# A change to a kernel

A Trainium2 kernel in Tile. Each change is traced through the code before it is run; then its result is given, and at the end why.

## The inputs

From the reference program:

~~~python
D_MODEL = 1024
BATCH = 1
SEQ = 1024
DEPTH = 1
DEC_BATCH = 8
DEC_SEQ = 8
PAST_LEN = 8192
PAGE_SIZE = 128
HEAD_DIM = 64
N_RET_HEADS = 8
RET_WIDTH = N_RET_HEADS * HEAD_DIM
N_SWA_HEADS = 8
N_SWA_KV = 2
SWA_GROUP = N_SWA_HEADS // N_SWA_KV
SWA_WIDTH = N_SWA_HEADS * HEAD_DIM
SWA_KV_WIDTH = N_SWA_KV * HEAD_DIM
MIX_WIDTH = RET_WIDTH + SWA_WIDTH
IN_WIDTH = 4 * RET_WIDTH + SWA_WIDTH + 2 * SWA_KV_WIDTH
D_FF = 4 * D_MODEL
WINDOW = 128
RET_CHUNK = 128
EPS = 1e-6
NEG_INF = -1e30
kernel_name = "hymba_retention_swa_sink_decode_step"
_drawn_inputs = setup_inputs
def setup_inputs(seed: int = 0) -> dict:
    key = jax.random.key(seed)
    ks = jax.random.split(key, 14)
    wb = min(WINDOW, PAST_LEN)
    f32 = jnp.float32
    return {
        "x_prompt": jax.random.normal(ks[0], (BATCH, SEQ, D_MODEL), f32),
        "x_sample": jax.random.normal(ks[1], (DEC_BATCH, DEC_SEQ, D_MODEL), f32),
        "state_ret": 0.5 * jax.random.normal(ks[2], (DEC_BATCH, N_RET_HEADS, HEAD_DIM, HEAD_DIM), f32),
        "cache_swa_k": jax.random.normal(ks[3], (DEC_BATCH, wb, N_SWA_KV, HEAD_DIM), f32),
        "cache_swa_v": jax.random.normal(ks[4], (DEC_BATCH, wb, N_SWA_KV, HEAD_DIM), f32),
        "norm_mix_gain": 1.0 + 0.02 * jax.random.normal(ks[5], (D_MODEL,), f32),
        "w_in": jax.random.normal(ks[6], (D_MODEL, IN_WIDTH), f32) * D_MODEL ** -0.5,
        "q_norm_gain": 1.0 + 0.02 * jax.random.normal(ks[7], (HEAD_DIM,), f32),
        "k_norm_gain": 1.0 + 0.02 * jax.random.normal(ks[8], (HEAD_DIM,), f32),
        "attn_sinks": jax.random.normal(ks[9], (N_SWA_HEADS,), f32),
        "w_out": jax.random.normal(ks[10], (MIX_WIDTH, D_MODEL), f32) * MIX_WIDTH ** -0.5,
        "norm_ffn_gain": 1.0 + 0.02 * jax.random.normal(ks[11], (D_MODEL,), f32),
        "w_up": jax.random.normal(ks[12], (D_MODEL, D_FF), f32) * D_MODEL ** -0.5,
        "w_down": jax.random.normal(ks[13], (D_FF, D_MODEL), f32) * D_FF ** -0.5,
    }
def setup_inputs(seed=0):
    import zlib
    import numpy as np
    out = dict(_drawn_inputs(seed))
    spreads = {}
    factors = {'q_norm_gain': 8.0, 'k_norm_gain': 2.961, 'norm_ffn_gain': 3.255, 'attn_sinks': 8.0}
    for name, (base, spread) in spreads.items():
        noise = np.random.default_rng([zlib.crc32(name.encode()), seed]).standard_normal(out[name].shape)
        drawn = base * np.exp(spread * noise) if base else spread * noise
        out[name] = __import__('jax').numpy.asarray(drawn.astype(out[name].dtype))
    for name, factor in factors.items():
        out[name] = (out[name] * factor).astype(out[name].dtype)
    return out
~~~

## The kernel

This version passes the check below. Parts that the changes do not touch are left out, as marked.

~~~python
from contextlib import ExitStack
from itertools import chain
import numpy as np
import concourse.bass as bass
import concourse.tile as tile
from concourse import mybir
from concourse._compat import with_exitstack
F32 = mybir.dt.float32
F32R = mybir.dt.float32r
AF = mybir.ActivationFunctionType
ALU = mybir.AluOpType
AX = mybir.AxisListType
PSUM = bass.MemoryType.PSUM
DRAM = bass.MemoryType.DRAM
TC_KW = {"schedule_with_timeline_sim": True}
P = 128
WARM = 18
T = 1088
NB = 8
Q = 272
CH = ((0, 384), (384, 384), (768, 320))
EPS = 1e-6
def tok_tile(t):
    off = 960 if t == 8 else t * 128
    c = min(off // 384, 2)
    return off, c, off - CH[c][0]
@with_exitstack
def hymba_layer(ctx: ExitStack, tc: tile.TileContext, a: dict, o: dict):
    nc = tc.nc
    const = ctx.enter_context(tc.tile_pool(name="const", bufs=1))
    front = ExitStack()
    slots = front.enter_context(tc.tile_pool(name="slots", bufs=1))
    proj = ExitStack()
    hn0x = ExitStack()
    hnp = {1: proj.enter_context(tc.tile_pool(name="hn1", bufs=1, side="right", reuse_waits="tile"))}
    ring = proj.enter_context(tc.tile_pool(name="ring", bufs=2, side="right", reuse_waits="tile"))
    hnp[2] = proj.enter_context(tc.tile_pool(name="hn2", bufs=1, side="right", reuse_waits="tile"))
    hnp[0] = hn0x.enter_context(tc.tile_pool(name="hn0", bufs=1, side="right", reuse_waits="tile"))
    scratch = ctx.enter_context(tc.tile_pool(name="scratch", bufs=1, space=DRAM))
    def slot(i, dt, name):
        return slots.tile([P, 3072], dt, tag=f"s{i}", name=name)
    def slot3(i, dt, name, cw):
        return slot(i, dt, name)[:, : 8 * cw].rearrange("p (k n) -> p k n", k=8)
    def hn_tile(x, c, cw):
        t_ = hnp[c].tile([P, 8 * cw], F32R, tag=f"hn{x}{c}", name=f"hn{x}{c}")
        return t_.rearrange("p (k n) -> p k n", k=8)
    def cload(name):
        t_ = const.tile(list(a[name].shape), F32, name="c_" + name)
        nc.sync.dma_start(t_, a[name])
        return t_
    def wload(src, kk, name, lo_eng="p", parts=2, after=()):
        hi = ring.tile([P, 2048], F32R, tag="whi", name=name + "_hi")
        lo = ring.tile([P, 2048], F32R, tag="wlo", name=name + "_lo")
        n = 2048 // parts
        after = list(after)
        for h in range(2):
            raw = ring.tile([P, 1024], F32, tag="raw", name=f"{name}_raw{h}", bufs=3)
# ... lines 58 to 68 left out
    ones = const.tile([P, 64], F32, name="ones")
    nc.vector.memset(ones, 1.0)
    warm = const.tile([P, 1], F32, name="warm")
# ... lines 72 to 74 left out
    def load_x(c, k, n):
        c0, cw = CH[c]
        nc.sync.dma_start(
            xs[c][:, k : k + n, :],
            a["xT"][:, 8 * c0 + k * cw : 8 * c0 + (k + n) * cw].rearrange("p (k n) -> p k n", k=n),
        )
# ... lines 81 to 90 left out
    mhalf = const.tile([P, 1], F32, name="mhalf")
    nc.vector.memset(mhalf, -0.5)
    nsinks = const.tile([P, 9], F32, name="nsinks")
    nc.vector.tensor_scalar_mul(nsinks, sinks, -1.0)
    qg8 = const.tile([P, 1], F32, name="qg8")
    nc.vector.tensor_scalar_mul(qg8, qkg[:, 0:1], 0.125)
    halves2 = const.tile([P, 2], F32, name="halves2")
# ... lines 98 to 101 left out
    nt = attn.enter_context(tc.tile_pool(name="nt", bufs=3))
    qr_d = scratch.tile([P, 4, T], F32, name="qr_d")
    kr_d = scratch.tile([P, 4, T], F32, name="kr_d")
    r_d = scratch.tile([T], F32, name="r_d")
    g_d = scratch.tile([P, 4, T], F32, name="g_d")
    ms_hi_d = scratch.tile([P, 4, T], F32, name="ms_hi_d")
    ms_lo_d = scratch.tile([P, 4, T], F32, name="ms_lo_d")
    y_d = scratch.tile([P, 4, 4, 2, Q], F32, name="y_d")
    wd_d = {f: scratch.tile([P, 2, 512], F32, name=f"wd_d{f}") for f in range(2, 6)}
    u_d = [scratch.tile([P, 2, 2, 7, Q], F32, name=f"u_d{g}") for g in range(8)]
    def rsqrt_inplace(ap, n):
        nc.gpsimd.tensor_tensor(ap, ap, mhalf.broadcast_to([P, n]), ALU.pow)
    def split_scaled(src, gain, hi, lo):
        nc.scalar.activation(hi, src, AF.Copy, scale=gain)
        nc.vector.scalar_tensor_tensor(lo, src, gain, hi.bitcast(F32), ALU.mult, ALU.subtract)
    def square_sum(acc, src, k, nm):
        cw = src.shape[-1]
        if k == 0:
            nc.scalar.activation(acc, src, AF.Square)
        else:
            sq = nt.tile([P, 512], F32, tag="ntmp", name=f"sq{nm}_{k}")
            nc.scalar.activation(sq[:, :cw], src, AF.Square)
            nc.vector.tensor_tensor(acc, acc, sq[:, :cw], ALU.add)
    def col_sums(out, src, rhs):
        for q in range(0, 128, 32):
            nc.tensor.matmul(out[q : q + 32], src[:, q : q + 32], rhs, start=True, stop=True)
    def inv_rms(acc, offs, rst, nm):
        n = len(offs)
        ps = psB.tile([P, 512], F32, tag="t2", name="psr" + nm)
        for i, r in enumerate(offs):
            col_sums(ps[:, i : i + 1], acc[:, r : r + 128], ones[:, 0:1])
        nc.vector.tensor_scalar(rst, ps[:, :n], 1.0 / 1024.0, EPS, ALU.mult, ALU.add)
        rsqrt_inplace(rst, n)
    def spread(rst, rsb):
        nc.sync.dma_start(r_d[0:1024].rearrange("(t p) -> p t", p=128), rst[:, :8])
        nc.sync.dma_start(r_d[1024:1088].rearrange("(p t) -> p t", t=1), rst[64:128, 8:9])
        nc.sync.dma_start(rsb, r_d.unsqueeze(0).broadcast_to([P, T]))
    OFFS = ((0, 128, 256), (0, 128, 256), (0, 128, 192))
    def mm3(ps, lh, ll, rh, rl, first, last, more=False):
        nc.tensor.matmul(ps, lh, rh, start=first, stop=False, skip_group_check=more)
        nc.tensor.matmul(ps, ll, rh, start=False, stop=False, skip_group_check=more)
        return nc.tensor.matmul(ps, lh, rl, start=False, stop=last, skip_group_check=more)
    psA = front.enter_context(tc.tile_pool(name="psA", bufs=3, space=PSUM))
    psB = front.enter_context(tc.tile_pool(name="psB", bufs=2, space=PSUM))
    wps = psB.tile([P, 512], F32, tag="t3", name="wps", bufs=1)
# ... lines 147 to 150 left out
    def bank(name):
        pool, tag, n = banks[turn[0] % 8]
        turn[0] += 1
        return pool.tile([P, 512], F32, tag=tag, bufs=n, name=name)
    hn = [tuple(hn_tile(x, c, CH[c][1]) for x in "hl") for c in (2, 1, 0)][::-1]
    rst = const.tile([P, 9], F32, name="rst")
    rsb = nt.tile([P, T], F32, tag="rsb", name="rsb", bufs=1)
    def squares_of(c):
        c0, cw = CH[c]
        for k in range(8):
            square_sum(rsb[:, c0 : c0 + cw], xs[c][:, k, :], k, f"m{c}")
# ... lines 162 to 167 left out
    def proj_tok(t, w, ps):
        _, c, r = tok_tile(t)
        hi, lo = hn[c]
        for k in range(8):
            lh, ll = hi[:, k, r : r + 128], lo[:, k, r : r + 128]
            mm3(ps[:, :256], lh, ll, w[0][:, k, :], w[1][:, k, :], k == 0, k == 7)
        return ps
    sp = attn.enter_context(tc.tile_pool(name="swa", bufs=2))
    def proj_feat(w, j, c, ps):
        cw = CH[c][1]
        for k in range(8):
            lh, ll = (w[i][:, k, j * 128 : j * 128 + 128] for i in range(2))
            mm3(ps[:, :cw], lh, ll, hn[c][0][:, k, :], hn[c][1][:, k, :], k == 0, k == 7)
        return ps
# ... lines 182 to 186 left out
    q8 = sp.tile([P, 8, 4, 8], F32, tag="q8", name="q8", bufs=1)
    nc.vector.memset(q8s, 0.0)
    slopes = sp.tile([P, 8], F32, tag="slopes", name="slopes", bufs=1)
    for h in range(8):
        nc.gpsimd.memset(slopes[:, h : h + 1], -(2.0 ** -(h + 1)))
    dtab = sp.tile([P, 256], F32, tag="dtab", name="dtab", bufs=1)
    nslope = sp.tile([P, 1], F32, tag="nslope", name="nslope", bufs=1)
    for d_, s_ in ((dtab, "dtab"), (nslope, "nslope")):
        nc.sync.dma_start(d_, a[s_])
    k8 = sp.tile([P, 192], F32, tag="k8", name="k8", bufs=1)
    v8 = sp.tile([64, 128], F32, tag="v8", name="v8", bufs=1)
    rq = sp.tile([P, 8, 2, 4], F32, tag="rq", name="rq", bufs=1)
    nsl = sp.tile([P, 8, 2, 4], F32, tag="nsl", name="nsl", bufs=1)
    def inv_rms_q(c):
        t_ = slice(3 * c, min(3 * c + 3, 8))
        n = t_.stop - t_.start
        rt8 = rst[:, t_].unsqueeze(2).broadcast_to([P, n, 8])
        rqf, nslf = (v[:, t_].rearrange("p t h j -> p t (h j)") for v in (rq, nsl))
        nc.vector.tensor_tensor(rqf, rqf, rt8, ALU.mult)
        nc.vector.tensor_tensor(rqf, rqf, rt8, ALU.mult)
        nc.vector.tensor_scalar(rqf, rqf, 1.0 / 64.0, EPS, ALU.mult, ALU.add)
        rsqrt_inplace(rq[:, t_].rearrange("p t h j -> p (t h j)"), 8 * n)
        nc.vector.tensor_tensor(rqf, rqf, rt8, ALU.mult)
        nc.vector.reciprocal(nslf, rqf)
        nc.vector.tensor_tensor(nslf, nslf, slopes.unsqueeze(1).broadcast_to([P, n, 8]), ALU.mult)
    def proj_q(blk, w):
        for c, (c0, cw) in enumerate(CH):
            for jj in range(2):
                j = 2 * blk + jj
                ps = proj_feat(w, jj, c, bank("psq"))
                sq = nt.tile([P, 512], F32, tag="ntmp", name="sqq")
# ... lines 218 to 231 left out
                pr = psB.tile([P, 512], F32, tag="t2", name="prq")
# ... lines 233 to 244 left out
    kl2 = [sl8[:, 2048:3072], sp.tile([P, 1024], F32R, tag="kl", name="kl", bufs=1)]
# ... lines 246 to 250 left out
    for t in range(9):
        off, c, r0 = tok_tile(t)
        rt = rst[:, t : t + 1]
        ps = proj_tok(t, w, psA.tile([P, 512], F32, tag="mm", name="pst"))
        sq = sp.tile([P, 128], F32, tag="hsq", name="hsq")
        nc.scalar.activation(sq, ps[:, :128], AF.Square, scale=rt)
        r = sp.tile([P, 2], F32, tag="hr", name="hr")
# ... lines 258 to 261 left out
        kn = sp.tile([P, 128], F32, tag="kn", name="kn")
# ... lines 263 to 266 left out
        pt = psB.tile([P, 512], F32, tag="t2", name="ptk")[:, :128]
# ... lines 268 to 288 left out
    def softmax(s, n, sk, nsk, nm, scale=None):
        mx = sp.tile([P, 4], F32, tag="mx", name="mx" + nm)
# ... lines 291 to 294 left out
        es = sp.tile([P, 4], F32, tag="es", name="es" + nm)
        nc.vector.tensor_tensor(es, sk, mx, ALU.add)
        ss = sp.tile([P, 4], F32, tag="ss", name="ss" + nm)
# ... lines 298 to 306 left out
    def transposed(s, j0, n, nm):
        pp = psB.tile([P, 512], F32, tag="t2", name="pp" + nm)
        for g in range(4):
            nc.tensor.transpose(pp[:n, g * 128 : g * 128 + 128], s[:, g, j0 : j0 + n], ident)
        return pp
    def mix_store(mh, ml, t0, n):
        for d_, m_ in ((ms_hi_d, mh), (ms_lo_d, ml)):
            nc.sync.dma_start(d_[:, :, t0 : t0 + n], m_[:, : 4 * n].bitcast(F32).rearrange("p (g n) -> p g n", g=4))
    def swa_block(c):
        pts = []
        mh = sp.tile([P, 512], F32R, tag="mh", name=f"mh{c}")
        ml = sp.tile([P, 512], F32R, tag="ml", name=f"ml{c}")
        k0 = max(c - 1, 0) * 128
        n = 128 if c == 0 else 256
        for kv in range(2):
# ... lines 322 to 324 left out
            qx = sp.tile([P, 4, 128], F32R, tag="qx", name="qx" + nm)
# ... lines 326 to 328 left out
            st = sp.tile([P, 4, 256], F32, tag="s", name="s" + nm, bufs=3)
            s = st[:, :, 256 - n :]
            for gg in range(2):
                ps = psB.tile([P, 512], F32, tag="t1", name="sc" + nm)
# ... lines 333 to 341 left out
            pt = sp.tile([P, 2, 512], F32, tag="pt", name="pt" + nm)
# ... lines 343 to 349 left out
        po = psB.tile([P, 512], F32, tag="t3", bufs=1, name=f"po{c}")
        first = None
# ... lines 352 to 370 left out
    pr = psB.tile([P, 512], F32, tag="t2", name="prq8")
# ... lines 372 to 374 left out
    rq8 = sp.tile([P, 8], F32, tag="rq8", name="rq8", bufs=1)
    nsl8 = sp.tile([P, 4], F32, tag="nsl8", name="nsl8", bufs=1)
# ... lines 377 to 393 left out
    s8 = sp.tile([P, 4, 256], F32, tag="s", name="s8", bufs=3)[:, :, :192]
    for tt in range(2):
        ps = psB.tile([P, 512], F32, tag="t1", name="sc8")
# ... lines 397 to 415 left out
    for h, n in ((0, 128), (1, 64)):
        pp = transposed(s8, h * 128, n, "s")
        pt = nt.tile([P, 512], F32, tag="ntmp", name=f"pt8{h}")
        nc.vector.tensor_copy(pt[:n], pp[:n])
        ptv.append(pt.rearrange("p (t b k r) -> p t b k r", t=4, b=2, k=2))
    po8 = psB.tile([P, 512], F32, tag="t3", bufs=1, name="po8")
# ... lines 422 to 429 left out
    mh = sp.tile([P, 512], F32R, tag="mh", name="mhs")
    ml = sp.tile([P, 512], F32R, tag="ml", name="mls")
# ... lines 432 to 436 left out
    for blk in range(4):
        w = wload(a["w_in"][3 + blk], 8, f"wqk{blk}")
        dst = qr_d if blk < 2 else kr_d
        for j in range(2):
            m = (blk % 2) * 2 + j
            for c, (c0, cw) in enumerate(CH):
                ps = proj_feat(w, j, c, psA.tile([P, 512], F32, tag="mm", name="psf"))
                st = sp.tile([P, 384], F32, tag="qkst", name="qkst")
                nc.vector.tensor_tensor(st[:, :cw], ps[:, :cw], rsb[:, c0 : c0 + cw], ALU.mult)
                nc.sync.dma_start(dst[:, m, c0 : c0 + cw], st[:, :cw])
    for blk in range(2):
        w = wload(a["w_in"][7 + blk], 8, f"wg{blk}")
        for j in range(2):
            for c, (c0, cw) in enumerate(CH):
                ps = proj_feat(w, j, c, psA.tile([P, 512], F32, tag="mm", name="psg"))
                st = sp.tile([P, 384], F32, tag="qkst", name="gst")[:, :cw]
# ... lines 453 to 457 left out
    rp = ret.enter_context(tc.tile_pool(name="ret", bufs=2, reuse_waits="tile"))
    for tag, n in (("gt", 4), ("osq", 1), ("kd", 1)):
        for i in range(n):
            rp.tile([P, 512], F32, tag=tag, name=f"{tag}_", bufs=n)
    last_load = [None]
    def ret_load(t, homes):
        off = tok_tile(t)[0]
        qt, kt = (
            pl.tile([P, 4, 128], F32, tag=n + "8" * (t == 8), name=f"{n}{t}", bufs=bufs)
            for n, (pl, bufs) in zip(("qt", "kt"), homes)
        )
        nc.sync.dma_start(qt, qr_d[:, :, off : off + 128])
        nc.sync.dma_start(kt, kr_d[:, :, off : off + 128])
        gt = rp.tile([P, 4, 128], F32, tag="gt", name=f"gt{t}", bufs=4)
        last_load[0] = nc.sync.dma_start(gt, g_d[:, :, off : off + 128])
        return qt, kt, gt
    loaded8 = ret_load(8, ((rp, 1), (rp, 1)))
    w_v = [wload(a["w_in"][9 + i], 4, f"wv{i}") for i in range(2)]
    decs = rp.tile([P, 48], F32, tag="decs", name="decs", bufs=1)
# ... lines 477 to 482 left out
    mixtok8 = rp.tile([P, 512], F32, tag="mixtok8", name="mixtok8", bufs=1)
    state = None
    states = [rp.tile([P, 4, 2, 64], F32, tag=f"state{i}", name=f"state{i}", bufs=1) for i in range(2)]
    for st_ in states:
        nc.gpsimd.memset(st_, 0.0)
    intra = rp.tile([P, 8, 128], F32, tag="intra", name="intra", bufs=1)
    qdec = rp.tile([P, 4, 128], F32, tag="qdec", name="qdec", bufs=1)
# ... lines 490 to 502 left out
    for i in range(3):
        rp.tile([P, 512], F32, tag="rpt", name="rpt_", bufs=3)
    rv = ret.enter_context(tc.tile_pool(name="retv", bufs=2, reuse_waits="tile"))
    for tag, n in (("vt", 5), ("mt", 2), ("qd", 1)):
        for i in range(n):
            rv.tile([P, 512], F32, tag=tag, name=f"{tag}_", bufs=n)
    vts = {}
    def value_block(t):
        vt = vts[t] = vt8 if t == 8 else rv.tile([P, 512], F32, tag="vt", name=f"vtr{t}", bufs=5)
        _, c, r = tok_tile(t)
        ps = psA.tile([P, 512], F32, tag="mm", name="pst")
        for k in range(8):
            lh, ll = (x[:, k, r : r + 128] for x in hn[c])
            ins = mm3(ps, lh, ll, w_v[k // 4][0][:, k % 4, :], w_v[k // 4][1][:, k % 4, :], k == 0, k == 7)
        nc.scalar.activation(vt, ps, AF.Copy, scale=rst[:, t : t + 1])
        return ins.ins
    def scaled_keys(kt, dec, nm, tag="kd"):
        pk = psB.tile([P, 512], F32, tag="t2", name="pk" + nm)
        for p_ in range(4):
            ins = nc.tensor.transpose(pk[:, p_ * 128 : p_ * 128 + 128], kt[:, p_, :], ident)
        kd = (rv if tag == "mt" else rp).tile([P, 512], F32, tag=tag, name="kd" + nm, bufs=1 + (tag == "mt"))
        nc.vector.tensor_tensor(
            kd.rearrange("p (h d) -> p h d", h=8), pk.rearrange("p (h d) -> p h d", h=8),
            dec.unsqueeze(2).broadcast_to([P, 8, 64]), ALU.mult,
        )
        return kd, ins
    def head_norm(po, mt, rr, nm):
        nr = rr.stop - rr.start
        sq = rp.tile([P, 512], F32, tag="osq", name="osq" + nm, bufs=1)
        nc.scalar.activation(sq[rr], po[rr], AF.Square)
        r = rp.tile([P, 8], F32, tag="orr", name="orr" + nm)
        nc.vector.tensor_reduce(r[rr], sq[rr].rearrange("p (h d) -> p h d", h=8), AX.X, ALU.add)
        nc.vector.tensor_scalar(r[rr], r[rr], 1.0 / 64.0, EPS, ALU.mult, ALU.add)
        nc.gpsimd.tensor_tensor(r[rr], r[rr], mhalf[rr].broadcast_to([nr, 8]), ALU.pow)
        nc.vector.tensor_tensor(
            mt[rr].rearrange("p (h d) -> p h d", h=8), po[rr].rearrange("p (h d) -> p h d", h=8),
            r[rr].unsqueeze(2).broadcast_to([nr, 8, 64]), ALU.mult,
        )
    def retention_decode():
# ... lines 542 to 544 left out
        for hh in range(2):
            ps = psB.tile([P, 512], F32, tag="t1", name="rsr8")
# ... lines 547 to 552 left out
            pt = rp.tile([P, 4, 128], F32, tag="rpt", name="rptr8", bufs=3)
# ... lines 554 to 567 left out
        po = psB.tile([P, 512], F32, tag="t3", bufs=1, name="ror8")
# ... lines 569 to 573 left out
        pc = psB.tile([P, 512], F32, tag="t2", name="pcr8")
# ... lines 575 to 593 left out
        for p_ in range(4):
            pu = psB.tile([P, 512], F32, tag="t2", name="pur8")
# ... lines 596 to 612 left out
    def retention_block(t):
# ... lines 614 to 624 left out
        for i in range(2):
            ps = psB.tile([P, 512], F32, tag="t1", name="rs" + nm)
# ... lines 627 to 629 left out
            pt = rp.tile([P, 4, 128], F32, tag="rpt", name="rpt" + nm, bufs=3)
# ... lines 631 to 635 left out
        po = psB.tile([P, 512], F32, tag="t3", bufs=1, name="ro" + nm)
# ... lines 637 to 642 left out
        if t:
            qd = rv.tile([P, 4, 128], F32, tag="qd", name="qd" + nm, bufs=1)
# ... lines 645 to 650 left out
        pu = psB.tile([P, 512], F32, tag="t2", name="pu" + nm)
# ... lines 652 to 673 left out
        mt = rv.tile([P, 512], F32, tag="mt", name="mt" + nm)
        head_norm(po, mt, slice(0, 128), nm)
        return mt, gt
    def mix_block(t, mt, gt):
        off, c, r0 = tok_tile(t)
        d0 = 64 if t == 8 else 0
        pm = psB.tile([P, 512], F32, tag="t2", name="pm")
# ... lines 681 to 694 left out
    def pool(name, bufs=1, side=None, space=None):
        kw = {"space": space} if space else {}
        return tc.tile_pool(name=name, bufs=bufs, side=side, reuse_waits="tile", **kw)
    def halve(hi, lo, src, lo_eng):
        nc.scalar.copy(hi, src)
        lo_eng.tensor_tensor(lo, src, hi.bitcast(F32), ALU.subtract)
    def wsplit(src, tag, name, lo_eng):
        w = (mid if tag == "wb" else mw).tile([P, 2, 512], F32R, tag=tag, name=name, bufs=4)
        halve(w[:, 0, :], w[:, 1, :], src, lo_eng)
        return w
    def rawload(src, name, tag="raw", pl=None):
        if tag == "rawb":
            t_ = ope.tile([P, 4, Q], F32, tag="op" + ("6h", "2h", "2l", "5h", "5l", "6l", "1h", "1l")[kept[0] % 8], name=name)
            raw = t_.rearrange("p k n -> p (k n)")[:, :1024]
            kept[0] += 1
        else:
            raw = mw.tile([P, 1024], F32, tag=tag, name=name, bufs=3)
        nc.scalar.dma_start(raw, src)
        return raw
    mix, acc, fs, last_out = {}, {}, {}, [None]
    def mix_load(s, pl):
        for x, d_ in zip("hl", (ms_hi_d, ms_lo_d)):
            t_ = mix[s, "a" + x] = pl.tile([P, 4, 2, Q], F32R, tag="mixa" + x, name=f"mixa{x}{s}")
            nc.sync.dma_start(
                t_.bitcast(F32).rearrange("p k h n -> p k (h n)"), d_[:, :, 2 * Q * s : 2 * Q * s + 2 * Q]
            )
    def wo_pair(s, m, half):
        raw = mw.tile([P, 1024], F32, tag="raw", name=f"wo{half}{s}_{m}_raw", bufs=3)
        c0 = 512 * (half == "a")
        nc.sync.dma_start(
            raw.rearrange("p (m n) -> p m n", m=2), a["w_out"][m : m + 2, :, c0 : c0 + 512].rearrange("m p n -> p m n")
        )
        for i in range(2):
            yield wsplit(raw[:, i * 512 : i * 512 + 512], "wa", f"wo{half}{s}_{m + i}", nc.vector)
    def out_half(s, half, ps, h, w, first, last):
        for k in range(4):
            lh, ll = (w[:, i, k * 128 : k * 128 + 128] for i in range(2))
            mh, ml = (mix[s, half + x][:, k, h, :] for x in "hl")
            last_out[0] = mm3(ps, lh, ll, mh, ml, first and k == 0, last and k == 3)
    def residual(s, m, pss):
        y = om.tile([P, 2, Q], F32, tag="y", name=f"y{s}_{m}", bufs=2)
# ... lines 736 to 740 left out
        if m > 5 and s == 0:
            f = mx0.tile([P, 2, Q], F32, tag=f"f{m}", name=f"f{s}_{m}")
        else:
            f = om.tile([P, 2, Q], F32, tag=f"f{min(m, 4)}", name=f"f{s}_{m}", bufs=1 + m // 4)
        fs[s, m] = f
        nc.scalar.activation(f, y, AF.Copy, scale=g_ffn[:, m : m + 1])
        def squares():
            if m == 0:
                acc[s] = mw.tile([P, 2, Q], F32, tag="acc", name=f"acc{s}")
                nc.scalar.activation(acc[s], y, AF.Square)
            else:
                sq = om.tile([P, 2, Q], F32, tag="sq", name=f"sq{s}_{m}")
                nc.scalar.activation(sq, y, AF.Square)
                nc.vector.tensor_tensor(acc[s], acc[s], sq, ALU.add)
        return squares
    def out_parts(s, ms, half, psum, pss):
        for m in ms:
            if m % 2 == 0:
                gen = wo_pair(s, m, half)
            w = next(gen)
            for h in range(2):
                if half == "a":
                    pss[m, h] = psum()
                out_half(s, half, pss[m, h], h, w, half == "a", half == "r")
# ... lines 765 to 767 left out
        def put(i, src):
            halve(ops[i][s][0][:, kk, :], ops[i][s][1][:, kk, :], src, nc.vector)
# ... lines 770 to 783 left out
    def norm(s):
        ps = psM.tile([P, 512], F32, tag="b", name=f"psr{s}")
        for h in range(2):
            for i, r in enumerate((0, 128, 144)):
                col_sums(ps[:, 3 * h + i : 3 * h + i + 1], acc[s][:, h, r : r + 128], ones[:, 0:1])
        rf = (rst, nsinks)[s][:, 0:6]
        nc.vector.tensor_scalar(rf, ps[:, :6], 1.0 / 1024.0, EPS, ALU.mult, ALU.add)
        rsqrt_inplace(rf, 6)
    def norm_spread(s, ins):
        rf = (rst, nsinks)[s][:, 0:6]
        for h in range(2):
            pb = psM.tile([P, 512], F32, tag="b", name=f"psn{s}{h}")
            for i, (c0, n) in enumerate(((0, 128), (128, 128), (256, 16))):
                with tc.issue_after(ins.ins):
                    nc.tensor.matmul(
                        pb[:, c0 : c0 + n], rf[:, 3 * h + i : 3 * h + i + 1].broadcast_to([P, 128]), ident[:, 128 - n :],
                        start=True, stop=True,
                    )
            nc.scalar.copy(rsf[:, s, h, :], pb[:, :Q])
    def queued(ins, f, *args):
        with tc.issue_after(ins):
            return f(*args)
# ... lines 806 to 816 left out
    def split_space(views):
        qbh, qbl, kk = views
        for v in (qbh, qbl):
            nc.scalar.activation(
                v.rearrange("p (r n) -> p r n", r=2),
                qdec.rearrange("p q n -> p (q n)").unsqueeze(1).broadcast_to([P, 2, 512]), AF.Copy, scale=0.0,
            )
        qbh, qbl = (v.rearrange("p (q h n) -> p q h n", q=4, h=2) for v in (qbh, qbl))
        kh, kl = (kk[:, i : i + 512].rearrange("p (q n) -> p q n", q=4) for i in (0, 512))
        return qbh, qbl, kh, kl
    qbh, qbl, kh, kl = split_space([ring.tile([P, 1024], F32R, tag="raw", name=f"qk{i}", bufs=3) for i in range(3)])
    for i, x in enumerate("hl"):
        mix[0, "r" + x] = slot(6 + i, F32R, "mixr" + x)[:, : 8 * Q].rearrange("p (k h n) -> p k h n", k=4, h=2)
    held, mxr, mxrx = {}, None, ExitStack()
# ... lines 831 to 846 left out
        held[t] = retention_block(t)
# ... lines 848 to 850 left out
    mw = ctx.enter_context(pool("mw", side="right"))
    rsf = mw.tile([P, 2, 2, Q], F32, tag="rsf", name="rsf")
    ox = ExitStack()
    om = ox.enter_context(pool("o", side="right"))
    for x in "hl":
        mix[1, "r" + x] = om.tile([P, 4, 2, Q], F32R, tag="mixr" + x, name="mixr1" + x)
# ... lines 857 to 859 left out
    early = lambda: psA.tile([P, 512], F32, tag="mm", name="pso")[:, :Q]
# ... lines 861 to 890 left out
    PROD = (1, 2, 6, 5, 7, 4, 3)
    B11, B21, B22, T1, T2, T3, T4 = range(7)
    RIGHT = {1: B11, 2: B21, 3: B22, 4: T4, 5: T1, 6: T2, 7: T3}
    psM = ctx.enter_context(pool("psM", 8, space=PSUM))
    def bank(name):
        return psM.tile([P, 512], F32, tag="b", name=name)[:, :Q]
    opx = ExitStack()
    ops = [[None, None] for _ in range(7)]
    ope = ctx.enter_context(pool("ope", side="left"))
    kept = [0]
    def operand_tiles(s):
        opp = opx.enter_context(pool(f"ops{s}", side="left"))
        for n, i in enumerate(PROD):
            ops[RIGHT[i]][s] = [
                (ope if s == 0 and n < 4 else opp).tile([P, 4, Q], F32R, tag=f"op{i}{x}", name=f"op{RIGHT[i]}_{s}{x}")
                for x in "hl"
            ]
    def left(order, src, name, lo_eng, raw_tag="raw", raw_pool=None, s_tag="S", s_pool=None, tags=("wa", "wb"), raws=None, sums=None, stored=None):
# ... lines 909 to 913 left out
        def comb(i, p_, q_, op):
            t_ = have[i] = (s_pool or mid).tile([P, 512], F32, tag=s_tag, name=f"{name}_s{i}", bufs=10 if s_tag == "Sb" else 4)
            last_comb[name, i] = nc.gpsimd.tensor_tensor(t_, p_, q_, op).ins
        for n, i in enumerate(order):
# ... lines 918 to 922 left out
            if i == 3:
                comb(3, a12, have[6], ALU.subtract)
            if i == 1 and stored is not None:
                w = (mid if tags[0] == "wb" else mw).tile([P, 2, 512], F32R, tag=tags[0], name=f"{name}_w1", bufs=4)
                nc.sync.dma_start(w.bitcast(F32), stored)
                yield w
                continue
            yield wsplit(have[i], tags[n % len(tags)], f"{name}_w{i}", lo_eng)
    last_comb = {}
    late = lambda: bank("pso")
    operand_tiles(0)
# ... lines 934 to 941 left out
    for ms in ((0, 1), (2, 3), (4, 5), (6, 7)):
# ... lines 943 to 945 left out
        if ms == (6, 7):
            r0 = [rawload(a["w_up"][0][:, i * 1024 : i * 1024 + 1024], f"wu0_r{i + 1}") for i in range(2)]
            s56 = mw.tile([P, 1024], F32, tag="raw", name="wu0_s56", bufs=3)
            nc.gpsimd.tensor_tensor(s56[:, :512], r0[1][:, :512], r0[1][:, 512:], ALU.add)
            nc.gpsimd.tensor_tensor(s56[:, 512:], s56[:, :512], r0[0][:, :512], ALU.subtract)
            gen0 = left(
                PROD, None, "wu0", nc.vector, tags=("wa", "wa", "wa", "wa", "wb", "wb", "wb"), raws=r0,
# ... lines 953 to 963 left out
    mid = ctx.enter_context(pool("w", side="right"))
    ux = ExitStack()
    um = ux.enter_context(pool("u", side="right"))
    last_sub, last_store, last_sq = {}, [None], [None]
    L2 = 4
    l2 = opx.enter_context(pool("l2", side="left"))
    quarter = {(kh, s): [t_[:, 2 * kh : 2 * kh + 2, :] for t_ in ops[B21][s]] for kh in range(2) for s in range(2)}
    tcomb = {i: [l2.tile([P, 2, Q], F32R, tag=f"x{i}{x}", name=f"x{i}{x}") for x in "hl"] for i in (2, 3, 4)}
    tcomb[1] = quarter[0, 1]
    RIGHT2 = {1: quarter[0, 0], 2: quarter[1, 0], 3: quarter[1, 1], 4: tcomb[4], 5: tcomb[1], 6: tcomb[2], 7: tcomb[3]}
    tp2 = {}
    def prepare():
        def split(i, k, src):
            with tc.issue_after(last_copy[0]):
                nc.scalar.copy(tcomb[i][0][:, k, :], src)
            nc.vector.tensor_tensor(tcomb[i][1][:, k, :], src, tcomb[i][0][:, k, :].bitcast(F32), ALU.subtract)
        def join(eng, behind, b, k, home=None):
            t_ = um.tile([P, Q], F32, tag="t2", name=f"e{k}", bufs=4) if home is None else home
            with tc.issue_after(behind):
                eng.tensor_tensor(t_, b[0][:, k, :].bitcast(F32), b[1][:, k, :].bitcast(F32), ALU.add)
            return t_
        first = []
        for k in range(2):
            home = None if k else pre.tile([P, 2, 256], F32, tag="pw", name="e12_0").rearrange("p a n -> p (a n)")[:, :Q]
            behind = last_comb["wu2", 7] if k else last_sub[1, 1]
            e22 = join(nc.vector, last_stt[0], quarter[1, 1], k)
            e21 = join(nc.gpsimd, behind, quarter[1, 0], k)
            e11 = join(nc.gpsimd, behind, quarter[0, 0], k)
            e12 = join(nc.vector, last_stt[0], quarter[0, 1], k, home)
            nc.vector.tensor_tensor(e22, e22, e12, ALU.subtract)
            nc.vector.tensor_tensor(e12, e12, e11, ALU.subtract)
            nc.vector.tensor_tensor(e11, e22, e11, ALU.add)
            nc.vector.tensor_tensor(e21, e21, e11, ALU.subtract)
            first.append(e12)
            yield
            split(3, k, e22)
            yield
            split(2, k, e11)
            yield
            split(4, k, e21)
            yield
        for k in range(2):
            split(1, k, first[k])
        yield
    def left2(fp, tags):
        raw = mid.tile([P, 1024], F32, tag="rawp", name=f"wp{fp}_r")
        nc.scalar.dma_start(
            raw.rearrange("p (f n) -> p f n", f=2), a["w_up"][fp : fp + 2, :, 512:1024].rearrange("f p n -> p f n")
        )
        a11, a12, a21, a22 = (raw[:, 256 * i : 256 * i + 256] for i in range(4))
        yield wsplit(raw[:, :512], tags[0], f"wp{fp}_a", nc.vector)
        s23, s14 = (mid.tile([P, 512], F32, tag="S", name=f"wp{fp}_s{i}", bufs=4) for i in (2, 1))
        s2, s3, s1, s4 = s23[:, :256], s23[:, 256:], s14[:, :256], s14[:, 256:]
        nc.gpsimd.tensor_tensor(s1, a21, a22, ALU.add)
        nc.gpsimd.tensor_tensor(s2, s1, a11, ALU.subtract)
        nc.gpsimd.tensor_tensor(s3, a11, a21, ALU.subtract)
        yield wsplit(s23, tags[1], f"wp{fp}_s23", nc.vector)
        w = (mid if tags[2] == "wb" else mw).tile([P, 2, 512], F32R, tag=tags[2], name=f"wp{fp}_d", bufs=4)
        halve(w[:, 0, :256], w[:, 1, :256], a22, nc.vector)
        yield w
        nc.gpsimd.tensor_tensor(s4, a12, s2, ALU.subtract)
        yield wsplit(s14, tags[3], f"wp{fp}_s14", nc.vector)
    def second(fp, tags):
        weights, banks, got = left2(fp, tags), {}, []
# ... lines 1028 to 1030 left out
        def product(i):
            n, c0, name = use[i]
            if n == len(got):
                got.append(next(weights))
            first = name not in banks
            if first:
                banks[name] = bank(f"ps2{name}")
            bk = banks[name]
            for k in range(2):
                lh, ll = (got[n][:, j, c0 + k * 128 : c0 + k * 128 + 128] for j in range(2))
                rh, rl = (v[:, k, :] for v in RIGHT2[i])
                mm3(bk, lh, ll, rh, rl, first and k == 0, k == 1, not first)
            f_, s = copies[i] if i in copies else sums[i]
            if i in copies:
                t_ = tp2[fp + f_, s] = um.tile([P, Q], F32, tag="t2", name=f"t2{fp + f_}_{s}", bufs=4)
# ... lines 1046 to 1050 left out
    def up(fp):
        trail = fp >= L2 - 1 and fp % 2 == 1 and fp < 15
        prods = PROD if fp < L2 else (1, 6, 5, 7, 4, 3) if fp == 15 else (1, 5, 6, 7, 4, 3)
        tags, tags2 = ("wa", "wb"), ("wb", "wb", "wa", "wa")
        if fp < L2 - 1:
            tags = ("wa", "wa", "wb", "wb")
        elif trail and fp < L2:
            tags, tags2 = ("wa", "wb", "wb", "wb", "wa", "wa", "wa"), ("wa", "wa", "wb", "wb")
        elif trail:
            tags = ("wa", "wa", "wa", "wb", "wb", "wb")
        gen = chain(ready, gen0) if fp == 0 else left(prods, a["w_up"][fp], f"wu{fp}", nc.vector, tags=tags)
        two = second(fp + 1, tags2) if trail else None
        x, y, z = ([bank(f"ps{n}{s}") if n != "y" or fp < L2 else None for s in range(2)] for n in "xyz")
        home = {1: (x, True), 2: (y, True), 6: (x, False), 5: (z, True), 7: (x, False), 4: (x, False), 3: (z, False)}
        ra, rb = ([um.tile([P, n, Q], F32, tag=f"r{n}{s}", name=f"r{n}t{fp}_{s}") for s in range(2)] for n in (2, 4))
        b1 = um.tile([P, 2, Q], F32, tag="b1", name=f"b1{fp}") if fp % 2 == 0 else mw.tile([P, 2, Q], F32, tag="acc", name=f"b1{fp}")
        held, wait, ws = {}, [], {}
# ... lines 1068 to 1074 left out
        def tq(n, s):
            return um.tile([P, Q], F32, tag="tq", name=f"{n}{fp}_{s}", bufs=6)
        def add(n, s, bank_):
            t_ = held[n, s]
            nc.vector.tensor_tensor(t_, t_, bank_, ALU.add)
            return t_
        def act(t_, src, s, h, dst):
            last_stt[0] = nc.vector.scalar_tensor_tensor(t_, src, 0.0, rsf[:, s, h, :], ALU.max, ALU.mult).ins
            return nc.scalar.activation(dst, t_, AF.Square)
        for i, s in order:
# ... lines 1085 to 1087 left out
            if i not in ws:
                behind = last_sub[0, 0] if (fp, i) in ((1, 3), (2, 6)) else None
                with tc.issue_after(behind) if behind else ExitStack():
                    ws[i] = next(gen)
            w = ws[i]
            bk, first = home[i][0][s], home[i][1]
            for k in range(4):
                lh, ll = (w[:, j, k * 128 : k * 128 + 128] for j in range(2))
                rh, rl = (ops[RIGHT[i]][s][j][:, k, :] for j in range(2))
                mm = mm3(bk, lh, ll, rh, rl, first and k == 0, k == 3, not first)
            if i == 1 and fp >= L2:
                t_ = tp2[fp, s]
                nc.vector.tensor_tensor(t_, t_, bk, ALU.add)
                act(t_, t_, s, 0, b1[:, s, :])
            elif i in (1, 6, 7):
                t_ = held[i, s] = tq(f"m{i}", s) if i > 1 else um.tile([P, Q], F32, tag="t2", name=f"m1{fp}_{s}", bufs=4)
                last_copy[0] = nc.scalar.copy(t_, bk).ins
            if i == 2:
                t_ = add(1, s, bk)
                wait.append((t_, t_, s, 0, b1[:, s, :]))
                if fp or s == 0:
                    act(*wait.pop())
            if fp == 2 and (i, s) in ((2, 1), (6, 0), (6, 1), (5, 0), (7, 1), (4, 0), (4, 1), (3, 1)) or (fp, i, s) == (3, 2, 1):
                next(ready2)
            if fp == 0 and (i, s) == (5, 0):
                norm(1)
            if fp == 0 and (i, s) == (5, 1):
                norm_spread(1, mm)
            if i == 7:
# ... lines 1117 to 1120 left out
            if i == 4:
                squared = act(tq("v", s), bk, s, 0, ra[s][:, 0, :])
                last_sq[0] = squared.ins
                nc.sync.dma_start(u_d[fp // 2][:, fp % 2, s, 1:3, :], ra[s])
                if s:
                    nc.sync.dma_start(u_d[fp // 2][:, fp % 2, :, 0, :], b1)
            if fp == 15 and s == 1 and i == 1:
                first_down(1, ("1h", "1l", "2h", "2l"))()
            if fp == 15 and s == 1 and i == 5:
                split6.append(first_down(6, ("6h", "6l", "5h", "5l")))
            if i == 3:
                t_ = add(6, s, bk)
                if fp == 15 and s:
                    with tc.issue_after(squared.ins):
                        split6[0]()
                b11, b21, b22 = b1[:, s, :], ra[s][:, 0, :], ra[s][:, 1, :]
                t1, t2, t3, t4 = (rb[s][:, i_, :] for i_ in range(4))
                r12 = t3
                act(t_, t_, s, 1, r12)
                eng = nc.vector if fp in (0, 15) and s else nc.gpsimd
                sub = lambda o_, p_, q_: eng.tensor_tensor(o_, p_, q_, ALU.subtract)
                sub(t1, r12, b11)
                sub(t2, b22, t1)
                last_sub[fp, s] = sub(t4, b21, t2).ins
                sub(t3, b22, r12)
                last_store[0] = nc.sync.dma_start(u_d[fp // 2][:, fp % 2, s, 3:, :], rb[s]).ins
    begun, raws1, sums1 = {}, [], {}
    def first_down(j, tags):
        u_raw, raw, u_hi, u_lo = (
            ope.tile([P, 4, Q], dt, tag="op" + tag, name=f"{n}0_{j}")
# ... lines 1151 to 1153 left out
        nc.scalar.dma_start(u_raw, u_d[0][:, :, :, RIGHT[j], :])
        raw = raw.rearrange("p k n -> p (k n)")[:, :1024]
        h = len(raws1) * 1024
        nc.scalar.dma_start(raw, a["w_down"][1][:, h : h + 1024])
        raws1.append(raw)
        begun[j] = u_hi, u_lo
        if j == 6:
            t_ = ope.tile([P, 4, Q], F32, tag="op1h", name="wd1_s56").rearrange("p k n -> p (k n)")
# ... lines 1162 to 1166 left out
    pre = opx.enter_context(pool("pre", side="left"))
    def split_down(f, c):
        w = pre.tile([P, 2, 256], F32R, tag="pw", name=f"pw{f}_{c}")
        with tc.issue_after(last_store[0]):
            nc.sync.dma_start(w[:, 1, :].bitcast(F32), a["w_down"][f][:, c : c + 256])
        yield
        with tc.issue_after(last_sq[0]):
            nc.scalar.copy(w[:, 0, :], w[:, 1, :].bitcast(F32))
        nc.vector.tensor_tensor(w[:, 1, :], w[:, 1, :].bitcast(F32), w[:, 0, :].bitcast(F32), ALU.subtract)
        nc.sync.dma_start(wd_d[f][:, :, c : c + 256], w.bitcast(F32))
        yield
    last_stt, last_copy, ready2 = [None], [None], prepare()
    pieces = chain(*(split_down(f, c) for f in range(2, 6) for c in (0, 256)))
    for fp in range(16):
# ... lines 1181 to 1186 left out
    DOWN = (1, 6, 7, 4, 5, 3, 2)
    INTO = {1: 0, 6: 1, 7: 3, 4: 2, 5: 3, 3: 1, 2: 0}
    accs, done, copied, added = {}, set(), {}, {}
    def act_tiles(g, i):
        ur = dn.tile([P, 4, 2, Q], F32, tag="ur", name=f"ur{g}_{i}", bufs=2)
        return ur, [dn.tile([P, 4, 2, Q], F32R, tag=f"u{x}", name=f"u{x}{g}_{i}", bufs=2) for x in "hl"]
    def half_tiles(t_, h):
        return t_[0][:, 2 * h : 2 * h + 2], [v[:, 2 * h : 2 * h + 2] for v in t_[1]]
# ... lines 1195 to 1198 left out
    accs[0] = dn.tile([P, 4, 2, Q], F32, tag="a0", name="a0")
    for g, (f0, nf) in enumerate(((0, 2), (2, 4), (6, 4), (10, 4), (14, 2))):
# ... lines 1201 to 1208 left out
        for i in DOWN:
# ... lines 1210 to 1235 left out
            if q_ not in accs:
                accs[q_] = dn.tile([P, 4, 2, Q], F32, tag=f"a{q_}", name=f"a{q_}")
# ... lines 1238 to 1256 left out
            if 0 <= n < 16:
                yt = dn.tile([P, 2, Q], F32, tag="yt", name=f"yt{n}", bufs=2)
# ... lines 1259 to 1262 left out
def _tables():
# ... lines 1264 to 1276 left out
    qdecS = np.tile(qdecP[:, :, 0:8], (1, 1, 8))
    decs = np.zeros((128, 48), f)
    decs[:, 0:8] = np.exp(lg[None, :] * (f(127.0) - i[:, None])).astype(f) * f(0.125)
    decs[64:, 8:16] = np.tile(np.exp(lg[None, :] * (f(7.0) - i[:8, None])).astype(f) * f(0.125), (8, 1))
# ... lines 1281 to 1308 left out
_OUTS = {
# ... lines 1310 to 1312 left out
def _layout(inp):
    f = {k: np.asarray(v) for k, v in inp.items()}
    ar = dict(_tables())
    xa = np.concatenate([f["x_prompt"][0], f["x_sample"].reshape(64, 1024)], axis=0)
    ar["xT"] = np.concatenate(
        [xa[c0 : c0 + cw].reshape(cw, 8, 128).transpose(2, 1, 0).reshape(128, 8 * cw) for c0, cw in CH], axis=1
    )
    ar["xY"] = xa.reshape(2, 544, 8, 128).transpose(3, 0, 2, 1)
    def quads(w):
        k, m = w.shape
        w = w.reshape(2, k // 256, 128, 2, m // 2).transpose(2, 3, 0, 1, 4)
        return w.reshape(128, 2 * k * m // 256)
    def kblocks(w, cols):
        return np.stack([w[:, cc].reshape(8, 128, 256).transpose(1, 0, 2).reshape(128, 2048) for cc in cols])
    r = np.arange
    qs_cols = 2048 + np.concatenate([np.concatenate([r(64) + j * 64, r(64) + (j + 4) * 64]) for j in range(4)])
    cols = [qs_cols[:256], qs_cols[256:], r(256) + 2560]
    cols += [r(256) + 256 * i for i in (0, 1, 2, 3, 6, 7)]
    w_v = f["w_in"][:, 1024:1536].reshape(2, 4, 128, 512).transpose(0, 2, 1, 3).reshape(2, 128, 2048)
    ar["w_in"] = np.concatenate([kblocks(f["w_in"], cols), w_v])
    rows = np.concatenate([r(512)] + [512 + r(64) + h * 64 for j in range(4) for h in (j, j + 4)])
    ar["w_out"] = f["w_out"][rows].reshape(8, 128, 8, 128).transpose(2, 1, 0, 3).reshape(8, 128, 1024)
    ar["w_up"] = np.stack([quads(f["w_up"][:, 256 * i : 256 * i + 256]) for i in range(16)])
    ar["w_down"] = np.stack([quads(f["w_down"][256 * i : 256 * i + 256]) for i in range(16)])
    ar["g_mix"] = f["norm_mix_gain"].reshape(8, 128).T
    ar["g_ffn"] = f["norm_ffn_gain"].reshape(8, 128).T
    ar["qkg"] = np.stack([np.tile(f["q_norm_gain"], 2), np.tile(f["k_norm_gain"], 2)], axis=1)
    sk = f["attn_sinks"]
    ar["sinks"] = np.concatenate([np.tile(sk[None], (128, 1)), np.tile(np.repeat(sk, 8), 2)[:, None]], axis=1)
    ar["kc"] = f["cache_swa_k"].reshape(8, 128, 128).transpose(2, 0, 1)
    ar["vc"] = f["cache_swa_v"].reshape(8, 128, 128).transpose(1, 0, 2)
    ar["s0"] = f["state_ret"].reshape(8, 4, 2, 64, 64).transpose(2, 3, 1, 0, 4).reshape(128, 4, 8, 64)
    return {k: np.ascontiguousarray(v) for k, v in ar.items()}
def _unlayout(r):
    y = r["yT"].reshape(128, 2, 2, 4, 2, Q).transpose(4, 2, 5, 1, 3, 0).reshape(T, 1024)
    st = r["st"].reshape(2, 64, 4, 64).transpose(2, 0, 1, 3).reshape(1, 8, 64, 64)
    kp = r["kp"].T.reshape(1, 128, 2, 64)
    vp = r["vp"].reshape(1, 128, 2, 64)
    s0 = r["s0"].reshape(2, 64, 4, 8, 64).transpose(3, 2, 0, 1, 4).reshape(8, 8, 64, 64)
    kc = r["kc"].transpose(1, 2, 0).reshape(8, 128, 2, 64)
    vc = np.concatenate([r["vc"].transpose(1, 0, 2), r["vc_new"].reshape(8, 8, 128)], axis=1).reshape(8, 128, 2, 64)
    outs = (y[:1024].reshape(1, 1024, 1024), y[1024:].reshape(8, 8, 1024), st, kp, vp, s0, kc, vc)
    return tuple(np.ascontiguousarray(v) for v in outs)
def kernel(**inputs):
    import concourse.bacc as _bacc
    from concourse.bass_utils import run_bass_kernel_spmd as _run
    arrays = _layout(inputs)
    nc = _bacc.Bacc("TRN2", target_bir_lowering=False, num_devices=1, dynamic_dma_scratch_size=1024)
    a = {k: nc.dram_tensor("in_" + k, v.shape, F32, kind="ExternalInput").ap() for k, v in arrays.items()}
    o = {k: nc.dram_tensor("out_" + k, s, F32, kind="ExternalOutput").ap() for k, s in _OUTS.items()}
    with tile.TileContext(nc, **TC_KW) as tc:
        hymba_layer(tc, a, o)
    r = _run(nc, [{"in_" + k: v for k, v in arrays.items()}], core_ids=[0])
    return _unlayout({k: np.asarray(r.results[0]["out_" + k]) for k in _OUTS})
~~~

## The check

Each version is built for the chip and then run in the instruction-level simulator with its race detector on. The run must end, and the outputs must be finite and agree with the reference within bounds. A version can fail by a data race, a semaphore race, a deadlock, NaN or inf, wrong values, a read of memory that it has not written, or a refusal by the build. The simulator fills memory that was never written with NaN and refuses most reads of bytes that still belong to an earlier tile. Tile gives a tile its slot at its first write; tiles of one tag take their slots in the order in which the code first writes them, while other ready work may be reordered; a deadlock over slots is found when the kernel is built.

## Change 1, to the kernel above

~~~diff
--- before.py
+++ after.py
@@ -982,19 +982,23 @@
             with tc.issue_after(behind):
                 eng.tensor_tensor(t_, b[0][:, k, :].bitcast(F32), b[1][:, k, :].bitcast(F32), ALU.add)
             return t_
-        first = []
+        home = pre.tile([P, 2, 256], F32, tag="pw", name="e12_0").rearrange("p a n -> p (a n)")[:, :Q]
+        e22 = join(nc.vector, last_stt[0], quarter[1, 1], 0)
+        e21 = join(nc.gpsimd, last_sub[1, 1], quarter[1, 0], 0)
+        e11 = join(nc.gpsimd, last_sub[1, 1], quarter[0, 0], 0)
+        e12 = join(nc.vector, last_stt[0], quarter[0, 1], 0, home)
+        first = [e12]
         for k in range(2):
-            home = None if k else pre.tile([P, 2, 256], F32, tag="pw", name="e12_0").rearrange("p a n -> p (a n)")[:, :Q]
-            behind = last_comb["wu2", 7] if k else last_sub[1, 1]
-            e22 = join(nc.vector, last_stt[0], quarter[1, 1], k)
-            e21 = join(nc.gpsimd, behind, quarter[1, 0], k)
-            e11 = join(nc.gpsimd, behind, quarter[0, 0], k)
-            e12 = join(nc.vector, last_stt[0], quarter[0, 1], k, home)
-            nc.vector.tensor_tensor(e22, e22, e12, ALU.subtract)
-            nc.vector.tensor_tensor(e12, e12, e11, ALU.subtract)
-            nc.vector.tensor_tensor(e11, e22, e11, ALU.add)
-            nc.vector.tensor_tensor(e21, e21, e11, ALU.subtract)
-            first.append(e12)
+            eng = nc.gpsimd if k else nc.vector
+            if k:
+                e22, e21, e11, e12 = (join(eng, last_comb["wu2", 7], quarter[q_], 1) for q_ in ((1, 1), (1, 0), (0, 0), (0, 1)))
+                first.append(e12)
+                yield
+            with tc.issue_after(last_comb["wu2", 3]) if k else ExitStack():
+                eng.tensor_tensor(e22, e22, e12, ALU.subtract)
+                eng.tensor_tensor(e12, e12, e11, ALU.subtract)
+                eng.tensor_tensor(e11, e22, e11, ALU.add)
+                eng.tensor_tensor(e21, e21, e11, ALU.subtract)
             yield
             split(3, k, e22)
             yield
@@ -1007,9 +1011,10 @@
         yield
     def left2(fp, tags):
         raw = mid.tile([P, 1024], F32, tag="rawp", name=f"wp{fp}_r")
-        nc.scalar.dma_start(
-            raw.rearrange("p (f n) -> p f n", f=2), a["w_up"][fp : fp + 2, :, 512:1024].rearrange("f p n -> p f n")
-        )
+        with tc.issue_after(last_sq[0]):
+            nc.scalar.dma_start(
+                raw.rearrange("p (f n) -> p f n", f=2), a["w_up"][fp : fp + 2, :, 512:1024].rearrange("f p n -> p f n")
+            )
         a11, a12, a21, a22 = (raw[:, 256 * i : 256 * i + 256] for i in range(4))
         yield wsplit(raw[:, :512], tags[0], f"wp{fp}_a", nc.vector)
         s23, s14 = (mid.tile([P, 512], F32, tag="S", name=f"wp{fp}_s{i}", bufs=4) for i in (2, 1))
@@ -1107,7 +1112,7 @@
                 wait.append((t_, t_, s, 0, b1[:, s, :]))
                 if fp or s == 0:
                     act(*wait.pop())
-            if fp == 2 and (i, s) in ((2, 1), (6, 0), (6, 1), (5, 0), (7, 1), (4, 0), (4, 1), (3, 1)) or (fp, i, s) == (3, 2, 1):
+            if fp == 2 and (i, s) in ((2, 1), (6, 0), (6, 1), (5, 0), (7, 1), (3, 0)) or fp == 3 and (i, s) in ((1, 0), (1, 1), (2, 0), (2, 1)):
                 next(ready2)
             if fp == 0 and (i, s) == (5, 0):
                 norm(1)
~~~

### Trace

1. Inventory, in diff order.
- `prepare()`, k=0: the four joins leave the loop. They write `e22`, `e21`, `e11` (pool `um`, tag `t2`, bufs=4) and `e12` (pool `pre`, tag `pw`).
- `prepare()`, k=1: the four joins go to GpSimd behind `last_comb["wu2", 7]`, with a new yield. The four combinations go to GpSimd behind `last_comb["wu2", 3]`.
- `left2`: the ACT-queue load of `rawp` gets `issue_after(last_sq[0])`.
- `up`: the `next(ready2)` points change. `(4,0)`, `(4,1)`, `(3,1)` of fp=2 go, `(3,0)` comes in, and fp=3 now has `(1,0)`, `(1,1)`, `(2,0)`, `(2,1)`.

2. Does the number of yields match the number of calls? Old generator: 4 per k plus the final one gives 9, against 8 calls at fp=2 and 1 at fp=3. New generator: k=0 yields 4 times (combinations, split 3, split 2, split 4), k=1 yields 5 times, and the final one makes 10. Calls: 6 at fp=2 and 4 at fp=3, so 10. There is no StopIteration, and the last piece still runs at (3, 2, 1).

3. New timetable. #1 (2;2,1): k=0 joins and combinations. #2 (6,0): split 3. #3 (6,1): split 2. #4 (5,0): split 4. #5 (7,1): k=1 joins. #6 (3,0): k=1 combinations. #7 fp=3 (1,0): `split(3, 1, e22)`. #8 (1,1): `split(2, 1, e11)`. #9 (2,0): `split(4, 1, e21)`. #10 (2,1): `split(1, ...)` twice. The lines that build `order` are left out; the pairing of numbers with places assumes s=0 before s=1, which step 7 relaxes.

4. Do the dictionary keys exist when read? `last_comb["wu2", 7]` is read at (7,1), after `ws[7] = next(gen)`. `last_comb["wu2", 3]` is read at (3,0), after `ws[3] = next(gen)`, which ran `comb(3, a12, have[6], ALU.subtract)` under name `wu2`. Both are GpSimd instructions and so are the instructions now queued behind them, so the edges point backwards on one engine.

5. Are the GpSimd operands legal and ordered? All are SBUF fp32 views of [P, 272]. The Trainium skill's GPSIMD engine reference says that core k serves its own 16 partitions; each of these ops reads the partitions that it writes, so no core reads another core's output. Crossing to ACT and DVE in the splits is ordinary tile dependency. Values are unchanged: e22-e12, e12-e11, e22+e11, e21-e11, in the same order. The sources `ops[B21]` are still intact: only `tcomb[1] = quarter[0, 1]` is overwritten, at #10, after the matmuls of (3;2,1) are traced.

6. Which `t2` slots are held during k=0? At fp=2, `m12_0` and `m12_1` take two. At #1, `e22`, `e21`, `e11` follow; the two free slots take the first pair, and `e11` waits for an `m12` tile, whose last readers (`add`, `act`) are traced by then and do not need the e tiles. At #5, the four k=1 joins need four slots: the remaining m12 slot and those of e22_0, e21_0, e11_0, whose readers are traced through #4. These releases depend on nothing later. So this part resolves.

7. Which `t2` slots are held when fp=3 begins? The comprehension calls `join(eng, ..., quarter[q_], 1)` with no `home`, so e22, e21, e11 and e12 of k=1 fill all four slots of `t2`. Their final readers are:
- e22: `split(3, 1)`, at #7;
- e11: `split(2, 1)`, at #8;
- e21: `split(4, 1)`, at #9;
- e12: `split(1, 1)`, at #10.

At the first i=1 trip of fp=3, fp is below L2=4, so the body takes `elif i in (1, 6, 7)` and writes `um.tile([P, Q], F32, tag="t2", name=f"m1{fp}_{s}", bufs=4)` by `last_copy[0] = nc.scalar.copy(t_, bk).ins`. That line stands before the `next(ready2)` line in the loop body. Whatever `order` holds, `add(1, s, bk)` at i=2 needs `held[1, s]`, so the earliest of the four fp=3 call points is an i=1 trip, and its copy is traced before #7. The copy `m13_0` is the fifth `t2` tile, so one of the four e tiles must be released first.

8. Can a later-traced split run ahead of that copy and free a slot? Other ready work may be reordered, so late tracing alone would not block. The split, however, is
`with tc.issue_after(last_copy[0]): nc.scalar.copy(tcomb[i][0][:, k, :], src)`.
At #7 `last_copy[0]` has just become the copy into `m13_0`. That edge holds the ACT copy of `split(3, 1, e22)` behind `m13_0`. The release of e22 depends on all its accessors, that ACT copy included. Hence: `m13_0` copy waits for a `t2` slot; e22's slot waits for split 3; split 3 waits for the `m13_0` copy.

9. Does another tile of the four break the ring? Splits 2, 4 and 1 at #8 to #10 are traced under `last_copy[0]` equal to `m13_0` or `m13_1`. `m13_1` must itself have a `t2` slot, after `m13_0` in the tag's order. No member gets out. `product` is partly left out; any further `t2` tile that it makes would only add demand, and it would not release an e tile of k=1.

10. Comparison with the old placement, to see that the ring is new. Old #6 to #8 fell at fp=2 (4,0), (4,1), (3,1), where `last_copy[0]` was an fp=2 copy into `tq` (i=7), outside the `t2` tag. Splits 3, 2 and 4 of k=1 could run, so three slots were released before `m13_0`, and only e12_1 stayed until #9. The change moves exactly those three splits past a `t2` write and ties them to it.

11. `left2` load: `last_sq[0]` is set by `act(...)`, an ACT activation, at i=4, and the DMA is issued on the ACT queue. By fp=3 an earlier trip has set it, so it is not None. The edge is backward and the data path is unchanged. The `pw` slot of e12_0 is taken at #1 and released at the last piece as before, at the same place (3;2,1).

12. Weighing. Operands, values, keys and the call count all hold. The slot cycle of steps 7 to 9 does not depend on timing: four live `t2` tiles, a fifth writer, and every releasing split ordered behind that writer. Slot deadlocks are found when the kernel is built, before any simulated race or value could show. The forecast is a deadlock over tag `t2`, met at the copy into `m13_0`.

Verdict before the run: it deadlocks (chance of passing: 4 in 100).

### Result

The version deadlocked.

~~~text
DeadlockException: Deadlock detected!
Tile rw0_1_10045 (needed by I-10049, InstDMACopy from kernel.py::1162) is waiting for a slot of tag 'op1l' of pool 'ope' (bufs=1); all of that tag's slots are held by op0_0l_5099.
Tile rw0_6_10115 (needed by I-10119, InstDMACopy from kernel.py::1162) is waiting for a slot of tag 'op6l' of pool 'ope' (bufs=1); all of that tag's slots are held by op4_0l_5103.
Tile ur0_1_10044 (needed by I-10048, InstDMACopy from kernel.py::1159) is waiting for a slot of tag 'op1h' of pool 'ope' (bufs=1); all of that tag's slots are held by op0_0h_5098.
Tile ur0_6_10114 (needed by I-10118, InstDMACopy from kernel.py::1159) is waiting for a slot of tag 'op6h' of pool 'ope' (bufs=1); all of that tag's slots are held by op4_0h_5102.
Tile m13_0_6753 (needed by I-6754, InstTensorCopy from kernel.py::1109) is waiting for a slot of tag 't2' of pool 'u' (bufs=4); all of that tag's slots are held by e1_6627, e1_6629, e1_6631, e1_6633.
Tile wu4_w1_7085 (needed by I-7086, InstTensorCopy from kernel.py::699) is waiting for a slot of tag 'wa' of pool 'mw' (bufs=4); all of that tag's slots are held by wp4_s23_6874, wu3_w3_7020, wu3_w4_6970, wu3_w7_6922.
Tile wu5_r2_7316 (needed by I-7317, InstDMACopy from kernel.py::712) is waiting for a slot of tag 'raw' of pool 'mw' (bufs=3); all of that tag's slots are held by wu4_r1_7081, wu4_r2_7083, wu5_r1_7314.
Tile wu4_w7_7182 (needed by I-7183, InstTensorCopy from kernel.py::699) is waiting for a slot of tag 'wb' of pool 'w' (bufs=4); all of that tag's slots are held by wp4_d_6959, wp4_s14_7007, wu3_w6_6838, wu4_w5_7122.
If the tiles on a line above must be live at the same time, raise bufs= for their tag or give some of them another tag.
  line 1368, in kernel: with tile.TileContext(nc, **TC_KW) as tc:
~~~

## Trying a fix

Steps 7 to 9 of the trace found this: `m13_0` waits for tag `t2` of pool `u` (bufs=4), held by `e1_6627`, `e1_6629`, `e1_6631` and `e1_6633`. The moved call places set it off; the repair gives splits 3, 2 and 4 of k=1 an fp=2 anchor.

~~~diff
--- before.py
+++ after.py
@@ -974,6 +974,6 @@
     tp2 = {}
     def prepare():
-        def split(i, k, src):
-            with tc.issue_after(last_copy[0]):
+        def split(i, k, src, behind=None):
+            with tc.issue_after(behind or last_copy[0]):
                 nc.scalar.copy(tcomb[i][0][:, k, :], src)
             nc.vector.tensor_tensor(tcomb[i][1][:, k, :], src, tcomb[i][0][:, k, :].bitcast(F32), ALU.subtract)
@@ -1000,10 +1000,11 @@
                 eng.tensor_tensor(e11, e22, e11, ALU.add)
                 eng.tensor_tensor(e21, e21, e11, ALU.subtract)
+            behind = last_copy[0] if k else None
             yield
-            split(3, k, e22)
+            split(3, k, e22, behind)
             yield
-            split(2, k, e11)
+            split(2, k, e11, behind)
             yield
-            split(4, k, e21)
+            split(4, k, e21, behind)
             yield
         for k in range(2):
~~~

The saved anchor is an fp=2 copy, so splits 3, 2 and 4 of k=1 need nothing of `m13_0`. They can run first and free three `t2` slots, leaving only e12 of k=1 until (3;2,1), as before the change. No tile, byte or call is added. The other tags in the message look like followers of the same stall. The main risk is a second ring through the new GpSimd edges or the `rawp` load, or a left-out product that reads `tcomb` before its split. Chance of passing: 83 in 100.

The patched version passed the check.

The pass confirms that the saved fp=2 anchor opens the ring. The patch cures the fault and loosens the edges of three splits instead of adding order. It gives up holding splits 3, 2 and 4 of k=1 behind the newest bank copy; the GpSimd work and the later calls stay. The patched version was not run on a chip.

## Why change 1 failed

A tile's slot passes on only when its last reader has run, so no reader that must release a slot may be ordered behind the write that waits for it. The first half comes from Tile's slot rule, the edge from `with tc.issue_after(last_copy[0])`. Before the change the three splits were traced at fp=2, where `last_copy[0]` named a copy outside the tag. That kept these lines safe.

On a chip. The build stops while the instructions are being ordered, so no program exists and nothing reaches a chip.

The trace in hindsight. The forecast of a deadlock was right. Step 8 decided it, with step 7's count of four slots. Recounted: ten yields against six calls at fp=2 and four at fp=3; the old form had nine against eight plus one. Step 10's placement of the old splits at `(4, 0)`, `(4, 1)`, `(3, 1)` also holds, as does `e12` of k=1 staying in `t2` until the ninth call. Step 3 assumed the left-out `order`; step 7 did without it through `held[1, s]`. Step 9 touched the partly left-out `product` but did not rest on it. The failing build could not test the values of step 5; the pass of the patched version, which keeps those lines, bears them out in the simulator.

To carry over. When a generator's pieces are moved to later call points, count the live tiles of each shared tag at the next allocation. Then re-read what a mutable handle such as `last_copy[0]` names at the new point, because it may now be the very copy that needs the slot.
